# A change to a kernel

A Trainium2 kernel in raw Bass. Each change is traced through the code before it is run; then its result is given, and at the end why.

## The inputs

From the reference program:

~~~python
D_MODEL = 1024
BATCH = 1
SEQ = 256
DEPTH = 1
MEM_LEN = 256
NSA_HEAD_DIM = 64
NSA_WIDTH = D_MODEL // 2
NSA_HEADS = NSA_WIDTH // NSA_HEAD_DIM
NSA_KV_GROUPS = 2
NSA_Q_PER_KV = NSA_HEADS // NSA_KV_GROUPS
CMP_BLOCK = 32
CMP_STRIDE = 16
CMP_HIDDEN = 2 * NSA_HEAD_DIM
SLC_BLOCK = 64
SLC_TOPN = 16
SLC_QBLOCK = 64
WIN = 512
WIN_QBLOCK = 128
FORCE_SCORE = 1e4
HG_DK = 128
HG_DV = HG_DK
HG_HEADS = (D_MODEL - NSA_WIDTH) // HG_DK
HG_CHUNK = 64
XA_HEADS = 4
XA_HEAD_DIM = D_MODEL // XA_HEADS
PEER_HEADS = 8
PEER_NKEYS = 128
PEER_N_EXPERTS = PEER_NKEYS * PEER_NKEYS
PEER_DKEY = 128
PEER_TOPK = 16
PEER_TOKEN_BLOCK = 128
IN_SPLITS = (NSA_WIDTH,) + (NSA_KV_GROUPS * NSA_HEAD_DIM,) * 6 + (NSA_HEADS * 3,) + (HG_HEADS * HG_DK, HG_HEADS * HG_DK, HG_HEADS * HG_DV, HG_HEADS * HG_DV)
IN_COLS = sum(IN_SPLITS)
LN_EPS = 1e-5
NEG_INF = -1e30
DEEPNORM_ALPHA = (2.0 * DEPTH) ** 0.25
DEEPNORM_BETA = (8.0 * DEPTH) ** -0.25
_drawn_inputs = setup_inputs
def setup_inputs(seed: int = 0) -> dict:
    key = jax.random.key(seed)
    ks = jax.random.split(key, 18)
    def nrm(k, shape, scale):
        return jax.random.normal(k, shape, jnp.float32) * scale
    D = D_MODEL
    return {
        'x': nrm(ks[0], (BATCH, SEQ, D), 1.0),
        'mem': nrm(ks[1], (BATCH, MEM_LEN, D), 1.0),
        'w_in': nrm(ks[2], (DEPTH, D, IN_COLS), D ** -0.5),
        'cmp_pos': nrm(ks[3], (DEPTH, 2, CMP_BLOCK, NSA_HEAD_DIM), 0.1),
        'cmp_w1': nrm(ks[4], (DEPTH, 2, CMP_BLOCK * NSA_HEAD_DIM, CMP_HIDDEN), (CMP_BLOCK * NSA_HEAD_DIM) ** -0.5),
        'cmp_w2': nrm(ks[5], (DEPTH, 2, CMP_HIDDEN, NSA_HEAD_DIM), CMP_HIDDEN ** -0.5),
        'hgrn_lb_logits': nrm(ks[6], (DEPTH + 1, HG_HEADS, HG_DK), 0.5),
        'hgrn_norm_w': 1.0 + nrm(ks[7], (DEPTH, HG_HEADS, HG_DV), 0.02),
        'w_out': nrm(ks[8], (DEPTH, D, D), D ** -0.5 * DEEPNORM_BETA),
        'xa_wq': nrm(ks[9], (DEPTH, D, D), D ** -0.5),
        'xa_wkv': nrm(ks[10], (DEPTH, D, 2 * D), D ** -0.5),
        'xa_wo': nrm(ks[11], (DEPTH, D, D), D ** -0.5 * DEEPNORM_BETA),
        'peer_wq': nrm(ks[12], (DEPTH, D, PEER_HEADS * PEER_DKEY), D ** -0.5),
        'peer_subkeys': nrm(ks[13], (DEPTH, PEER_HEADS, 2, PEER_NKEYS, PEER_DKEY // 2), (PEER_DKEY // 2) ** -0.5),
        'peer_down': nrm(ks[14], (DEPTH, PEER_N_EXPERTS, D), D ** -0.5),
        'peer_up': nrm(ks[15], (DEPTH, PEER_N_EXPERTS, D), DEEPNORM_BETA),
        'ln_g': 1.0 + nrm(ks[16], (DEPTH, 3, D), 0.02),
        'ln_b': nrm(ks[17], (DEPTH, 3, D), 0.02),
    }
def setup_inputs(seed=0):
    import zlib
    import numpy as np
    out = dict(_drawn_inputs(seed))
    spreads = {}
    factors = {'hgrn_norm_w': 3.239}
    for name, (base, spread) in spreads.items():
        noise = np.random.default_rng([zlib.crc32(name.encode()), seed]).standard_normal(out[name].shape)
        drawn = base * np.exp(spread * noise) if base else spread * noise
        out[name] = jnp.asarray(drawn.astype(out[name].dtype))
    for name, factor in factors.items():
        out[name] = (out[name] * factor).astype(out[name].dtype)
    return out
~~~

## The kernel

This version passes the check below. Parts that the changes do not touch are left out, as marked.

~~~python
import numpy as np
import concourse.bass as bass
import concourse.mybir as mybir
FP32 = mybir.dt.float32
F32R = mybir.dt.float32r
BF16 = mybir.dt.bfloat16
F16 = mybir.dt.float16
U32 = mybir.dt.uint32
U16 = mybir.dt.uint16
ACT = mybir.ActivationFunctionType
ALU = mybir.AluOpType
AX = mybir.AxisListType
P = 128
D = 1024
S = 256
NT = S // P
KD = D // P
HD = 64
NH = 8
G = 2
REP = NH // G
CB, CS = 32, 16
NC = (S - CB) // CS + 1
HH = 4
XH = 4
PH = 8
# ... lines 27 to 29 left out
ALPHA = 2.0 ** 0.25
EPS = 1e-5
VG = 2 * P + 3 * NH
RUNS = [("kc", "T", 0, 1), ("vc", "T", 0, 1), ("ks", "T", 0, 1), ("kw", "T", 0, 1), ("q", "T", 0, 4),
# ... lines 34 to 41 stand in the diff
        at.setdefault(name, len(tiles))
        for i in range(i0, i0 + count):
# ... lines 44 to 51 stand in the diff
                cols = VG if name == "vg" else 512
                per = D // cols
                k = 0
                while k < KD:
                    m = min(per, KD - k)
                    tiles.append((name, kind, i, k, m, cols, k == 0, k + m == KD, use))
                    k += m
                use += NT
    return tiles, at, use
TILES, AT, USES = plan()
N1 = len(TILES)
DEPTH = 4
EARLY = 8
LAST = 4
RING = 5
GATE_SCALE = 2.0 ** 15
HALF = E_TILES // 2
TOK = 8
# ... lines 70 to 84 stand in the diff
        if first:
            for t in range(1 if kind == "T" else NT):
                home = {("wo", 0): 2, ("wo", 1): 4, ("xo", 1): 4}.get((name, i))
                where.append((use + t) % 2 if home is None else home + t)
    before = [max((v for v in range(u) if where[v] == where[u]), default=None) for u in range(len(where))]
    return where, before
BANK, BEFORE = banks()
FIRST_HALVES = [n for n, (name, *_, last, use) in enumerate(TILES) if name in VECTOR_READS and last]
UNITS = []
for pair in range(REP // 2):
    UNITS += [(b, pair, t) for b in range(2) for t in range(NT)] + [(2, pair, 0)]
XU = len(UNITS)
def order():
    out = []
    n = 0
    def gemm(k):
        nonlocal n
        for _ in range(k):
            out.append(("gemm", n))
            if AT["hf"] <= n < AT["hf"] + HH:
                out.append(("decay", n - AT["hf"]))
            n += 1
# ... lines 107 to 120 left out
    last = XU - 1
# ... lines 122 to 155 left out
    joint = range(n, n + JOINT)
# ... lines 157 to 163 left out
    assert n == AT["xq"]
    gemm(AT["xq"] - n)
    for stage in range(XH + 2):
        first = n
        bare(1)
        if 0 <= stage - 1 < XH:
            out.append(("cross_weigh", stage - 1))
        bare(1 if stage < XH else 0)
# ... lines 172 to 191 stand in the diff
def slots():
    held, count, before, arrived = {}, [0] * EARLY, [], []
    for n in range(ALL):
        q = slot(n)
        before.append(held.get(q))
        held[q] = n
        count[q] += 16 if n else 0
# ... lines 199 to 204 stand in the diff
    for j in range(E_TILES):
        out.append(("down", j))
        if j == 30:
            out.append(("softmax", 0))
        if j >= 22 and j % 2 == 0 and (j - 22) // 2 < DECODE:
            out.append(("decode", (j - 22) // 2))
        if j == 44:
            out.append(("index", 0))
# ... lines 213 to 228 left out
class Steps:
    def __init__(self, engine, semaphore):
        self.engine, self.semaphore, self.count = engine, semaphore, 0
# ... lines 232 to 235 left out
    def wait(self, count=None):
        self.engine.wait_ge(self.semaphore, self.count if count is None else count)
def build(nc, a):
    from contextlib import ExitStack
    ctx = ExitStack()
    with ctx:
        base = -(-nc.sbuf_base // 32) * 32
        place = {"at": base}
        def sb(name, shape, dt=FP32, at=None):
            size = int(np.prod(shape[1:])) * {FP32: 4, F32R: 4, BF16: 2, F16: 2, U32: 4}[dt]
            size = -(-size // 32) * 32
            where = place["at"] if at is None else at
            if at is None:
                place["at"] += size
            return nc.alloc_sbuf_tensor_at(name, shape, dt, offset=where)
        def ps(name, shape, dt=FP32):
            return ctx.enter_context(nc.psum_tensor(name, shape, dt))
        def sem(name):
            return ctx.enter_context(nc.semaphore(name))
        ident = sb("ident", [P, P])
# ... lines 256 to 258 left out
        b_hi = sb("b_hi", [P, KD, S], F32R)
        b_lo = sb("b_lo", [P, KD, S], F32R)
        hi = [sb(f"hi{i}", [P, D], F32R) for i in range(DEPTH)]
        raw, lo = [], []
# ... lines 263 to 302 left out
        act_at = place["at"]
        place["at"] += 1024
        assert place["at"] <= nc.sbuf_usable_end, place["at"] - nc.sbuf_usable_end
        ln_last = sb("ln_last", [P, 2, D], at=B_at)
        act_hi_at = (late_at, late_at + 2048, B_at + 8192, B_at + 9216)
        act_lo_at = (late_at + 1024, act_at, B_at + 10240, B_at + 11264)
        a_hi = [sb(f"act_hi{i}", [P, S], F32R, at=act_hi_at[i]) for i in range(4)]
        a_lo = [sb(f"act_lo{i}", [P, S], F32R, at=act_lo_at[i]) for i in range(4)]
# ... lines 311 to 318 stand in the diff
        xT = sb("xT", [P, KD, S], at=xk_at)
        xq_at = place["at"]
        xq = sb("xq", [P, KD, S])
        memT = sb("memT", [P, KD, S], at=xq_at)
        xv_at = place["at"]
        xv = sb("xv", [P, NT, D])
# ... lines 325 to 361 left out
        oh = sb("oh", [P, NT, 512], at=hq_at)
# ... lines 363 to 374 left out
        mv = sb("mv", [P, NT, 2])
# ... lines 376 to 378 left out
        qryT = sb("qryT", [P, PH, S], at=xk_at)
# ... lines 380 to 384 left out
        psG = [ps(f"psG{i}", [P, 512]) for i in range(2)]
        psS = ps("psS", [P, 1024])
        psT = ps("psT", [P, 1024])
        psO = ps("psO", [P, 1024])
        psM = psO[:, 512:1024]
        bank = (psG[0][:], psG[1][:], psO[:, 0:512], psO[:, 512:1024], psS[:, 0:512], psS[:, 512:1024])
        raw_in = [sem(f"raw_in{i}") for i in range(EARLY)]
        hi_done, lo_done, lo_pool, tile_used = sem("hi_done"), sem("lo_done"), sem("lo_pool"), sem("tile_used")
        x_in = [sem(f"x_in{i}") for i in range(4)]
        first_in = [sem(f"first_in{i}") for i in range(2)]
        first_hi, first_lo = sem("first_hi"), sem("first_lo")
        mem_in, const_in, comp_in = sem("mem_in"), sem("const_in"), sem("comp_in")
        rec_in, xtok_in, subk_in, ln_in = sem("rec_in"), sem("xtok_in"), sem("subk_in"), sem("ln_in")
        shift_in, out_done = sem("shift_in"), sem("out_done")
        mask_in, w1_in, norm_in = sem("mask_in"), sem("w1_in"), sem("norm_in")
        split_hi, split_lo = sem("split_hi"), sem("split_lo")
        act_took, dve_took = sem("act_took"), sem("dve_took")
        took = (act_took, dve_took)
        blocks_ready, hidden_done, parts_ready, hidden_out, tanh_done, gelu_ready = (
            sem("blocks_ready"), sem("hidden_done"), sem("parts_ready"), sem("hidden_out"), sem("tanh_done"),
            sem("gelu_ready"))
        cmp_done, cmp_out = sem("cmp_done"), sem("cmp_out")
        s_done, max_done, exp_done, weighed, turned, probsT_ready, pv_done = (
            sem("s_done"), sem("max_done"), sem("exp_done"), sem("weighed"), sem("turned"), sem("probsT_ready"),
            sem("pv_done"))
        pair_hi, pair_lo = sem("pair_hi"), sem("pair_lo")
        lb_exp, lb_max = sem("lb_exp"), sem("lb_max")
        att_zero, decay_ready, level_done, level_merged, factors_ready = (
            sem("att_zero"), sem("decay_ready"), sem("level_done"), sem("level_merged"), sem("factors_ready"))
        off_ready, read_done, read_out_ready, var_ready, std_ready, rec_ready = (
            sem("off_ready"), sem("read_done"), sem("read_out_ready"), sem("var_ready"), sem("std_ready"),
            sem("rec_ready"))
        turn_done, turn_hi, turn_lo = sem("turn_done"), sem("turn_hi"), sem("turn_lo")
        norm_ready, half_ready = sem("norm_ready"), sem("half_ready")
        cross_scored, cross_max, cross_exp, cross_weighed, cross_turned, cross_probsT, cross_valued = (
# ... lines 420 to 426 stand in the diff
        one_ready, gates_done, gated = (
            sem("one_ready"), sem("gates_done"), sem("gated"))
        act_hi, act_lo = sem("act_hi"), sem("act_lo")
        dve_step, silu_ready = sem("dve_step"), sem("silu_ready")
        first_half, third_quarter = sem("first_half"), sem("third_quarter")
        block = ctx.enter_context(nc.Block())
        def unit(u):
# ... lines 434 to 439 stand in the diff
            return columns.rearrange("p (n b l) -> p n b l", b=2, l=L)[:, :, 1, :]
        def cross_half(h):
            return slice(h % 2 * 512, h % 2 * 512 + 512)
        @block.sync
        def _(sp):
            for i in range(4):
                part = slice(2 * i, 2 * i + 2)
                sp.dma_start(xT[:, part, :], a["xT"][:, part, :]).then_inc(x_in[i], 16)
                if i % 2 == 0:
                    half = slice(i * D // 4, (i + 2) * D // 4)
                    sp.dma_start(raw[0][:, half], a["w_stream"][0][:, half]).then_inc(first_in[i // 2], 16)
            for n in range(1, ALL):
                if SLOT_BEFORE[n] is not None:
                    sp.wait_ge(tile_used, SLOT_BEFORE[n] + 1)
                src = a["w_stream"][n] if n < DOWN else a["down"][n - DOWN] if n < UP else a["up"][n - UP]
                sp.dma_start(raw[slot(n)][:], src).then_inc(raw_in[slot(n)], 16)
                if 3 <= n < 7:
                    kv, part = (n - 3) // 2, slice((n - 3) % 2 * CB // 4, ((n - 3) % 2 + 1) * CB // 4)
                    sp.dma_start(w1[:, kv, part, :], a["w1"][:, kv, part, :]).then_inc(w1_in, 16)
                if n == 16:
                    sp.dma_start(memT[:], a["memT"]).then_inc(mem_in, 16)
            for t in range(NT):
                for c, ready in ((0, half_ready), (1, norm_ready)):
                    cols = slice(c * 512, (c + 1) * 512)
                    sp.wait_ge(ready, 2 * NT + t + 1)
                    sp.dma_start(a["out"][t * P:(t + 1) * P, cols], x2[:, t, cols]).then_inc(out_done, 16)
            sp.wait_ge(out_done, 16 * 2 * NT)
        @block.gpsimd
        def _(pool):
# ... lines 469 to 475 left out
            pool.wait_ge(act_took, 2)
# ... lines 477 to 484 left out
            for i, name in enumerate(("ln_g", "ln_b")):
                pool.dma_start(ln_gb[:, i, :], a[name][0:1, :].broadcast_to([P, D])).then_inc(ln_in, 16)
            pool.wait_ge(norm_ready, NT)
            for i, name in enumerate(("ln_g", "ln_b")):
                pool.dma_start(ln_gb[:, i, :], a[name][1:2, :].broadcast_to([P, D])).then_inc(ln_in, 16)
            pool.dma_start(subk[:], a["subk"]).then_inc(subk_in, 16)
            for dst, name in ((iota16, "iota16"), (iota, "iota")):
# ... lines 492 to 498 stand in the diff
                pool.dma_start(ln_last[:, i, :], a[name][2:3, :].broadcast_to([P, D])).then_inc(ln_in, 16)
        @block.scalar
# ... lines 501 to 509 stand in the diff
                    return
                act.wait_ge(tile_used, n + 1)
                if kind == "T":
                    src = psG[use % 2][:, 0:S]
# ... lines 514 to 521 stand in the diff
                    act.activation(dst, src, ACT.Copy).then_inc(act_took, 1)
                    return
                for t in range(NT):
                    src = bank[BANK[use + t]]
                    if name == "mv" and i == 0 and t == 0:
                        act.wait_ge(silu_ready, NT)
                    if name == "vg":
                        act.activation(vg[:, t, 0:2 * P], src[:, 0:2 * P], ACT.Copy)
                        act.activation(vg[:, t, 2 * P:VG], src[:, 2 * P:VG], ACT.Tanh, scale=0.5).then_inc(act_took, 1)
                    elif name == "hv":
                        act.activation(hv[:, t, :], src, ACT.Copy).then_inc(act_took, 1)
                    elif name == "hg":
                        act.activation(hg[:, t, :], src, ACT.Copy)
                        act.activation(hg_t[:, t, :], src, ACT.Tanh, scale=0.5).then_inc(act_took, 1)
                    else:
                        act.activation(xv[:, t, i * 512:(i + 1) * 512], src, ACT.Copy).then_inc(act_took, 1)
            def exp_unit(u):
# ... lines 539 to 542 left out
                if b == 2:
                    act.activation(probs[:, 0:heads * NC], cmp_s[:, :, :].rearrange("p h n -> p (h n)"), ACT.Exp)\
                        .then_inc(exp_done, 1)
                    return
                for r in range(heads):
                    last = act.activation(probs[:, r * S:r * S + keys], psS[:, r * S:r * S + keys], ACT.Exp,
# ... lines 549 to 561 left out
            def cross_exps(h):
# ... lines 563 to 567 left out
                for t in range(NT):
                    at = h % 2 * 512 + t * S
                    last = act.activation(probs[:, at:at + S], psS[:, at:at + S], ACT.Exp,
# ... lines 571 to 580 left out
            for i in range(4):
                part = slice(2 * i, 2 * i + 2)
                act.wait_ge(x_in[i], 16)
                act.activation(o_hi[:, part, :], xT[:, part, :], ACT.Copy).then_inc(split_hi, 1)
                if i % 2 == 0:
                    half = slice(i * D // 4, (i + 2) * D // 4)
# ... lines 587 to 591 left out
            for what, i in ORDER:
                if what in ("gemm", "bare"):
                    take(i)
                    split(i + DEPTH)
                    if i == AT["hv"]:
                        act.wait_ge(mem_in, 16)
                        act.activation(b_hi[:], memT[:], ACT.Copy).then_inc(split_hi, 1)
# ... lines 599 to 601 left out
                elif what == "hidden":
                    act.wait_ge(hidden_done, 1)
                    act.activation(parts[:], psM[:, 0:P], ACT.Copy).then_inc(parts_ready, 1)
                elif what == "gelu":
                    act.wait_ge(hidden_done, 2)
                    act.activation(hx[:], psM[:, P:P + 2 * G * NC], ACT.Copy).then_inc(hidden_out, 1)
                    act.wait_ge(hidden_out, 2)
                    act.activation(hy[:], hy[:], ACT.Tanh, scale=(2 / np.pi) ** 0.5).then_inc(tanh_done, 1)
                elif what == "compressed":
                    act.wait_ge(cmp_done, 1)
                    act.activation(kcmp[:], psM[:, 192:192 + NC], ACT.Copy)
                    act.activation(vcmp[:], psM[0:NC, 256:256 + P], ACT.Copy).then_inc(cmp_out, 1)
# ... lines 614 to 616 left out
                    take_probsT(i)
                elif what == "gather":
                    act.wait_ge(pv_done, 5 * (i + 1))
                    act.activation(pair_of(i)[0], psO[:, 0:512].rearrange("p (j n) -> p j n", n=S), ACT.Copy)\
# ... lines 621 to 626 stand in the diff
                    cross_take(i)
                elif what == "cross_values":
                    act.wait_ge(cross_valued, i + 1)
                    act.activation(b_hi[:, 2 * i:2 * i + 2, :], psO[:, cross_half(i)].rearrange("p (k c) -> p k c", c=S),
                                   ACT.Copy).then_inc(cross_hi, 1)
                elif what == "level" and i[0] == 8:
                    act.wait_ge(level_done, 17)
                    act.activation(att_off[:], psM, ACT.Copy).then_inc(off_ready, 1)
                elif what == "read_out":
                    act.wait_ge(read_done, i + 1)
                    act.activation(oh[:, i, :], psO[:, i * 512:(i + 1) * 512], ACT.Copy).then_inc(read_out_ready, 1)
                elif what == "route":
                    for u in range(i * NT, (i + 1) * NT):
                        act.wait_ge(score_done, u + 1)
                        act.activation(route_s[:, u % NT * PH + i, :],
                                       (psO, psS)[u % 4 // 2][:, u % 2 * 512:u % 2 * 512 + S], ACT.Copy)\
                            .then_inc(score_out, 1)
# ... lines 644 to 646 left out
                elif what == "norm":
                    w, t = i
                    act.wait_ge(var_ready, 3 + w * NT + t)
                    act.activation(std[:, t, 0:1], mv[:, t, 1:2], ACT.Sqrt).then_inc(std_ready, 1)
                elif what == "turn":
                    t = i % 2
                    dst = o_hi if i < 4 else b_hi
# ... lines 654 to 661 stand in the diff
                if what == "down":
                    act.wait_ge(tile_used, DOWN + j + 1)
                    act.activation(H[:, j, :], psG[j % 2][:, 0:S], ACT.Gelu).then_inc(h_out, 1)
                    split(DOWN + j + DEPTH)
# ... lines 666 to 668 left out
                elif what == "index":
                    act.wait_ge(index_done, 3)
                    act.activation(g_hi[:], psO[:, 2 * S:3 * S], ACT.Copy, scale=GATE_SCALE).then_inc(index_out, 1)
# ... lines 672 to 674 left out
                elif what == "act":
# ... lines 676 to 679 left out
                    if j >= 4:
                        act.wait_ge(tile_used, UP + j - 3)
                    act.activation(a_hi[j % 4][:], H[:, j, :], ACT.Copy).then_inc(act_hi, 1)
                elif what == "up" and j + DEPTH < E_TILES:
                    split(UP + j + DEPTH)
# ... lines 685 to 687 left out
        @block.vector
        def _(dve):
            step = Steps(dve, dve_step)
            def rest(n):
# ... lines 692 to 698 stand in the diff
                if not last:
                    return
                src, dst = (x_tok, x1) if name == "wo" else (x1, x2)
                if name == "wo" and i == 0:
                    dve.wait_ge(xtok_in, 16)
                for t in tokens:
                    if t == 0:
                        dve.wait_ge(first_half, FIRST_HALVES.index(n) + 1)
                    else:
                        dve.wait_ge(tile_used, n + 1)
                    z = dst[:, t, i * 512:(i + 1) * 512]
                    dve.scalar_tensor_tensor(out=z, in0=src[:, t, i * 512:(i + 1) * 512], scalar=ALPHA,
                                             in1=bank[BANK[use + t]], op0=ALU.mult, op1=ALU.add)\
                        .then_inc(dve_took, 1)
                    dve.wait_ge(dve_took, TAKEN[use + t][1])
                    step(dve.bn_stats(stats[:, t, i, :], z))
# ... lines 715 to 812 left out
            for i in range(4):
                part = slice(2 * i, 2 * i + 2)
# ... lines 815 to 817 left out
                if i % 2 == 0:
                    half = slice(i * D // 4, (i + 2) * D // 4)
# ... lines 820 to 825 left out
            def route(h):
# ... lines 827 to 863 left out
            for what, i in ORDER:
# ... lines 865 to 871 left out
                elif what == "blocks":
# ... lines 873 to 880 left out
                    for kv in range(2):
                        for g in range(G):
                            src = kcp[:, kv, g, :]
                            src = bass.AP(tensor=src.tensor, offset=src.offset,
                                          ap=[list(src.ap[0]), [2, CB // 2], [CS, NC]])
                            last = dve.tensor_tensor(blk[:, kv, :, g * NC:(g + 1) * NC], src,
# ... lines 887 to 978 left out
                elif what == "rms":
# ... lines 980 to 989 left out
                    step(dve.tensor_tensor(oh[:, i, :], oh[:, i, :], hg[:, i, :], ALU.mult))
# ... lines 991 to 994 left out
                elif what == "turn_lo":
                    t = i % 2
                    dst, rounded = (o_lo, o_hi) if i < 4 else (b_lo, b_hi)
# ... lines 998 to 1010 stand in the diff
            step.wait()
            step(dve.tensor_copy(gate_z[:], chosen_s[:, :, 0]))
            step(dve.tensor_scalar(picked_ab[:, 0, :], picked_p[:], 4, None, ALU.logical_shift_right))
            step(dve.tensor_scalar(picked_ab[:, 1, :], picked_p[:], 15, None, ALU.bitwise_and))
            step.wait()
            dve.tensor_tensor(chosen_s[:], chosen_s[:], gate_z[:].unsqueeze(2).broadcast_to([P, PH * NT, TOPK]),
                              ALU.subtract).then_inc(shifted, 1)
# ... lines 1018 to 1022 left out
            def decode(i):
                c, first = i // 4, i // 2 % 2 * PH
# ... lines 1025 to 1052 left out
            def one_hot(g):
                half, t0, s = g // GROUPS, g % GROUPS * TOK, g % 2
# ... lines 1055 to 1068 left out
            def apply_gates(g):
                half, t0, s = g // GROUPS, g % GROUPS * TOK, g % 2
# ... lines 1071 to 1098 left out
            for t in range(NT):
                if t == 0:
                    dve.wait_ge(first_half, len(FIRST_HALVES) + 1)
                for c in range(2):
                    if t == 1:
                        dve.wait_ge((third_quarter, tile_used)[c], (1, N1 + 2 * E_TILES - LAST + 1)[c])
# ... lines 1105 to 1114 left out
        def _(pe):
            def three(out, hi_l, lo_l, hi_r, lo_r, start, stop):
                pe.matmul(out, hi_l, hi_r, start=start, stop=False)
                pe.matmul(out, hi_l, lo_r, start=False, stop=False)
                return pe.matmul(out, lo_l, hi_r, start=False, stop=stop)
            def lo_wait(n):
                if POOL_FROM <= n < POOL_TO:
                    pe.wait_ge(lo_pool, n - POOL_FROM + 1)
                else:
                    pe.wait_ge(lo_done, n + 1 if n < POOL_FROM else n + 1 - (POOL_TO - POOL_FROM))
            def gemm(n):
                name, kind, i, k0, m, cols, first, last, use = TILES[n]
                act_hi_t, act_lo_t = (b_hi, b_lo) if name in ("mk", "mv", "xo", "pq") else (o_hi, o_lo)
                if n:
                    lo_wait(n)
                if name == "mk" and i == 0:
                    pe.wait_ge(split_lo, 5)
# ... lines 1132 to 1139 stand in the diff
                    for u in range(use, use + (1 if kind == "T" else NT)):
                        if BEFORE[u] is not None:
                            v, count = TAKEN[BEFORE[u]]
                            pe.wait_ge(took[v], count)
                    if BANK[use] == 2:
# ... lines 1145 to 1154 stand in the diff
                    for k in range(KD):
                        if turned_in and k % 4 == 0:
                            pe.wait_ge(turn_lo, turned_in - 1 + k // 4)
                        if n == 0 and k % 4 == 0:
# ... lines 1159 to 1161 left out
                        mm = three(psG[use % 2][:, 0:S], wh[:, k, :], wl[:, k, :], act_hi_t[:, k, :],
                                   act_lo_t[:, k, :], k == 0, k == KD - 1)
                else:
                    for t in range(NT):
                        if turned_in:
                            pe.wait_ge(turn_lo, t + 1)
                        for kk in range(m):
                            cut = slice(kk * cols, (kk + 1) * cols)
                            k = k0 + kk
                            left_hi, left_lo = (p_hi, p_lo) if name == "wo" and k < 2 else (act_hi_t, act_lo_t)
                            mm = three(bank[BANK[use + t]][:, 0:cols], left_hi[:, k, t * P:(t + 1) * P],
                                       left_lo[:, k, t * P:(t + 1) * P], hi[s][:, cut], lo[slot(n)][:, cut],
                                       k == 0, k == KD - 1)
# ... lines 1175 to 1196 stand in the diff
                    pe.wait_ge(const_in, 16 * 5)
                    pe.wait_ge(act_took, TAKEN[TILES[AT["vg"]][8] + 1][1])
                if b == 2:
                    pe.wait_ge(cmp_out, 1)
                    pe.wait_ge(exp_done, u)
                    for tj in range(NT * 2):
                        for group in range(G):
                            rows, col = slice(group * HD, (group + 1) * HD), group * 512 + tj * 16
# ... lines 1205 to 1208 left out
                if u:
                    pe.wait_ge(exp_done, u)
# ... lines 1211 to 1236 left out
            def values(u):
                b, g, t, heads, keys = unit(u)
                pe.wait_ge(probsT_ready, u + 1)
                first = u % (XU // 2) == 0
# ... lines 1241 to 1269 left out
            def cross_probs(h):
# ... lines 1271 to 1278 left out
                mm.then_inc(cross_turned, 1)
            def cross_values(h):
                pe.wait_ge(cross_probsT, h + 1)
                if h >= 2:
                    pe.wait_ge(cross_lo, h - 1)
                turned_probs = probsT[:, cross_half(h)].rearrange("p (t k n) -> p t k n", t=NT, k=2)
                for d in range(2):
                    at = h % 2 * 512 + d * S
                    for kb in range(2):
                        mm = pe.matmul(psO[:, at:at + S].rearrange("p (t n) -> p t n", t=NT),
                                       xv[:, kb, (2 * h + d) * P:(2 * h + d + 1) * P], turned_probs[:, :, kb, :],
                                       start=kb == 0, stop=kb == 1)
                mm.then_inc(cross_valued, 1)
            for what, i in ORDER:
# ... lines 1293 to 1299 stand in the diff
                    for m in range(CB // 4):
                        for q in range(4):
                            kv, k = q // 2, q % 2 * CB // 4 + m
                            mm = pe.matmul(psM[32 * q:32 * (q + 1), 0:P], blk[:, kv, k, :], w1[:, kv, k, :],
# ... lines 1304 to 1367 left out
                elif what == "route":
                    if i == 0:
                        pe.wait_ge(subk_in, 48)
                        pe.wait_ge(cross_lo, XH)
                    pe.wait_ge(act_took, TAKEN[TILES[AT["pq"] + i][8]][1])
                    for u in range(i * NT, (i + 1) * NT):
                        if u >= 4:
                            pe.wait_ge(score_out, u - 3)
                        t = u % NT
                        pe.matmul((psO, psS)[u % 4 // 2][:, u % 2 * 512:u % 2 * 512 + S],
                                  qryT[:, i, t * P:(t + 1) * P], subk[:, i, :], start=True, stop=True)\
                            .then_inc(score_done, 1)
                elif what == "turn":
                    t = i % 2
# ... lines 1382 to 1389 stand in the diff
                    elif i in (4, 5):
                        pe.wait_ge(half_ready, i - 1)
                        pe.wait_ge(cross_lo, XH)
                    for k in range(KD) if i >= 2 else range(KD // 2, KD):
# ... lines 1394 to 1403 stand in the diff
                n = DOWN + j
# ... lines 1405 to 1411 stand in the diff
                               k == 0, k == KD - 1)
                mm.then_inc(tile_used, 1)
            def gates(g):
                s = g % 2
# ... lines 1416 to 1424 left out
                mm.then_inc(gates_done, 1)
            def last(j0):
                for t in range(NT):
                    cut = slice(t * P, (t + 1) * P)
# ... lines 1429 to 1435 stand in the diff
                            for left, right, sp in ((a_hi[j % 4], hi[s], False), (a_hi[j % 4], lo[slot(n)], False),
                                                    (a_lo[j % 4], hi[s], stop)):
                                for c in columns:
                                    mm = pe.matmul((psS, psT)[t][:, c * 512:(c + 1) * 512], left[:, cut],
                                                   right[:, c * 512:(c + 1) * 512], start=False, stop=sp)
                        mm.then_inc(first_half if t == 0 else third_quarter if columns == (0,) else tile_used, 1)
            def up(j):
# ... lines 1443 to 1449 stand in the diff
                                            (a_lo[j % 4], hi[s], False)):
                        for c in range(2):
                            mm = pe.matmul((psS, psT)[t][:, c * 512:(c + 1) * 512], left[:, cut],
                                           right[:, c * 512:(c + 1) * 512], start=st, stop=False)
                mm.then_inc(tile_used, 1)
            for what, j in TABLE_ORDER:
# ... lines 1456 to 1463 left out
                elif what == "index":
                    pe.wait_ge(gate_ready, 1)
                    pe.wait_ge(score_out, PH * NT)
                    for q in range(3):
                        for t in range(NT):
                            src = (chosen[:, 0], chosen[:, 1], chosen_s[:])[q]
# ... lines 1470 to 1474 left out
def stream(w_in, w_out, xa_wq, xa_wkv, xa_wo, peer_wq):
# ... lines 1476 to 1478 left out
    wo = np.concatenate([w_out[:512].reshape(G, REP, HD, D).transpose(1, 0, 2, 3).reshape(512, D), w_out[512:]])
# ... lines 1480 to 1483 left out
    for n, (name, kind, i, k0, m, cols, first, last, use) in enumerate(TILES):
# ... lines 1485 to 1541 left out
~~~

## The check

Each version is built for the chip and then run in the instruction-level simulator with its race detector on. The run must end, and the outputs must be finite and agree with the reference within bounds. A version can fail by a data race, a semaphore race, a deadlock, NaN or inf, wrong values, a read of memory that it has not written, or a refusal by the build. The simulator fills memory that was never written with NaN and refuses most reads of bytes that still belong to an earlier tile.

## Change 1, to the kernel above

~~~diff
--- before.py
+++ after.py
@@ -34,8 +34,9 @@
         ("vg", "R", 0, 1), ("hq", "T", 0, HH), ("hf", "T", 0, HH), ("hv", "R", 0, 1), ("hg", "R", 0, 1),
         ("mk", "T", 0, KD), ("mv", "R", 0, 1), ("wo", "R", 0, 2), ("mv", "R", 1, 1), ("xq", "T", 0, KD),
         ("xo", "R", 0, 2), ("pq", "T", 0, KD)]
-CROSS_TILES = [(0, 0), (1, 0), (0, 2), (0, 4), (0, 6), (1, 2), (1, 4), (1, 6)]
-JOINT = 3
+OUTPUT_TILES = {"wo": [(0, 0), (0, 2), (1, 0), (1, 2), (0, 4), (0, 6), (1, 4), (1, 6)],
+                "xo": [(0, 0), (1, 0), (0, 2), (0, 4), (0, 6), (1, 2), (1, 4), (1, 6)]}
+JOINT, CROSS_JOINT, AHEAD = 3, 6, 4
 def plan():
     tiles, at, use = [], {}, 0
     for name, kind, i0, count in RUNS:
@@ -44,8 +45,8 @@
             if kind == "T":
                 tiles.append((name, kind, i, 0, KD, P, True, True, use))
                 use += 1
-            elif name == "xo":
-                for half, k in CROSS_TILES if i == 0 else ():
+            elif name in OUTPUT_TILES:
+                for half, k in OUTPUT_TILES[name] if i == 0 else ():
                     tiles.append((name, kind, half, k, 2, 512, k == 0, k + 2 == KD, use + half * NT))
                 use += NT
             else:
@@ -70,15 +71,18 @@
 GROUPS = S // TOK
 VECTOR_READS = ("wo", "xo")
 def consumers():
-    count, out = [0, 0], []
+    count, out = 0, []
     for name, kind, i, k0, m, cols, first, last, use in TILES:
         if first:
-            v = int(name in VECTOR_READS)
+            if name in VECTOR_READS:
+                for t in range(NT):
+                    out.append((1, 4 * VECTOR_READS.index(name) + i + 2 * t + 1))
+                continue
             for _ in range(1 if kind == "T" else NT):
-                count[v] += 1
-                out.append((v, count[v]))
-    return out, count
-TAKEN, TAKEN_ALL = consumers()
+                count += 1
+                out.append((0, count))
+    return out
+TAKEN = consumers()
 def banks():
     where = []
     for name, kind, i, k0, m, cols, first, last, use in TILES:
@@ -172,20 +176,25 @@
         out += [("feed_lo", m) for m in range(first, n)]
         out += [(what, stage - lag) for lag, what in ((2, "cross_values"), (1, "cross_probs"), (0, "cross_scores"))
                 if 0 <= stage - lag < XH]
-    gemm(AT["pq"] - JOINT - n)
-    joint = range(n, n + JOINT)
-    n += JOINT
-    out += [("joint", joint[0]), ("norm", (1, 0))] + [("feed", m) for m in joint]
-    out += [("norm", (1, 1)), ("turn", 4), ("turn", 5), ("turn_lo", 4), ("turn_lo", 5)] + [("feed_lo", m) for m in joint]
-    gemm(1)
-    for h in range(PH):
+    assert n == AT["pq"] - CROSS_JOINT
+    joint = range(n, n + CROSS_JOINT)
+    n += CROSS_JOINT
+    out += [("part", (m, 0)) for m in joint]
+    out += [("feed", m) for m in joint[:4]] + [("feed_lo", m) for m in joint[:4]] + [("norm", (1, 0))]
+    out += [("part", (m, 1)) for m in joint[:4]] + [("feed", m) for m in joint[4:]]
+    out += [("turn", 4), ("half", 1), ("turn_lo", 4)] + [("part", (m, 1)) for m in joint[4:]]
+    out += [("feed", n), ("feed", n + 1), ("norm", (1, 1)), ("early", 0), ("turn", 5), ("turn_lo", 5)]
+    out += [("early_take", 0), ("feed", n + 2), ("feed", n + 3), ("early", 1), ("early_take", 1)]
+    n += AHEAD
+    out += [("route", h) for h in range(2)]
+    for h in range(2, PH):
         gemm(min(1, N1 - n))
         out.append(("route", h))
     return out
 ORDER = order()
 DOWN, UP = N1, N1 + E_TILES
 ALL = N1 + 2 * E_TILES
-POOL_FROM, POOL_TO = N1 - 4, N1 + 24
+POOL_FROM, POOL_TO = N1 - 6, N1 + 24
 DECODE = 8
 def slot(n):
     return n % EARLY if n < N1 else (n - N1 + N1 % EARLY) % RING
@@ -199,6 +208,18 @@
         arrived.append(count[q])
     return before, arrived
 SLOT_BEFORE, ARRIVED = slots()
+def hi_slot(n):
+    q = (n - AT["xo"]) % (2 * DEPTH)
+    if AT["xo"] <= n < N1 and q >= DEPTH:
+        return q
+    return n % DEPTH
+def hi_slots():
+    held, before = {q: AT["xo"] - 1 for q in range(DEPTH, 2 * DEPTH)}, []
+    for n in range(ALL):
+        before.append(held.get(hi_slot(n)))
+        held[hi_slot(n)] = n
+    return before
+HI_BEFORE = hi_slots()
 def table_order():
     out = []
     g = 0
@@ -311,8 +332,10 @@
         place["at"] = R_at
         for i in range(RING, EARLY):
             raw_slot(i)
+        o_at = place["at"]
         o_hi = sb("o_hi", [P, KD, S], F32R)
         o_lo = sb("o_lo", [P, KD, S], F32R)
+        hi += [sb(f"hi{DEPTH + i}", [P, D], F32R, at=o_at + i * D * 4) for i in range(DEPTH)]
         ln_gb = sb("ln_gb", [P, 2, D])
         xk_at = place["at"]
         xk = sb("xk", [P, KD, S])
@@ -420,7 +443,7 @@
             sem("cross_scored"), sem("cross_max"), sem("cross_exp"), sem("cross_weighed"), sem("cross_turned"),
             sem("cross_probsT"), sem("cross_valued"))
         cross_hi, cross_lo = sem("cross_hi"), sem("cross_lo")
-        score_done, score_out = sem("score_done"), sem("score_out")
+        score_done, score_out, early_done = sem("score_done"), sem("score_out"), sem("early_done")
         h_out = sem("h_out")
         shifted, gate_exp, gate_ready, index_done, index_out = (
             sem("shifted"), sem("gate_exp"), sem("gate_ready"), sem("index_done"), sem("index_out"))
@@ -434,6 +457,10 @@
             b, pair, t = UNITS[u]
             return b, pair, t, REP if b < 2 else G * NT * 2, P * (t + 1) if b < 2 else NC
         TURNED = (1, 2, 4, 6, 8, 10)
+        def turned_out(i, b):
+            return psG[i][:] if i < 2 else turned_bank(i)[:, b * 512:(b + 1) * 512]
+        def turned_bank(i):
+            return psT if i in (2, 5) else psO
         def pair_of(p):
             return (p_hi[:], p_lo[:]) if p == 0 else (o_hi[:, 2:4, :], o_lo[:, 2:4, :])
         def later_half(columns, L):
@@ -492,7 +519,7 @@
                 pool.dma_start(dst[:], a[name]).then_inc(subk_in, 16)
             for n in range(POOL_FROM, POOL_TO):
                 pool.wait_ge(hi_done, n + 1)
-                pool.tensor_tensor(lo[slot(n)][:], raw[slot(n)][:], hi[n % DEPTH][:].bitcast(FP32), ALU.subtract)\
+                pool.tensor_tensor(lo[slot(n)][:], raw[slot(n)][:], hi[hi_slot(n)][:].bitcast(FP32), ALU.subtract)\
                     .then_inc(lo_pool, 1)
             pool.wait_ge(h_out, E_TILES)
             for i, name in enumerate(("ln_g", "ln_b")):
@@ -501,9 +528,9 @@
         def _(act):
             def split(n):
                 act.wait_ge(raw_in[slot(n)], ARRIVED[n])
-                if n >= DEPTH:
-                    act.wait_ge(tile_used, n - DEPTH + 1)
-                act.activation(hi[n % DEPTH][:], raw[slot(n)][:], ACT.Copy).then_inc(hi_done, 1)
+                if HI_BEFORE[n] is not None:
+                    act.wait_ge(tile_used, HI_BEFORE[n] + 1)
+                act.activation(hi[hi_slot(n)][:], raw[slot(n)][:], ACT.Copy).then_inc(hi_done, 1)
             def take(n):
                 name, kind, i, k0, m, cols, first, last, use = TILES[n]
                 if not last or name in VECTOR_READS:
@@ -514,8 +541,6 @@
                     if name == "hf":
                         act.activation(Fa[:, i * S:(i + 1) * S], src, ACT.Tanh, scale=0.5).then_inc(act_took, 1)
                         return
-                    if name == "pq" and i == 0:
-                        act.wait_ge(cross_turned, XH)
                     dst = {"kc": kvc[:, 0, :], "vc": kvc[:, 1, :], "ks": kT[0][:], "kw": kT[1][:],
                            "q": qT[:, i % REP, :], "hq": hq[:, i % HH, :], "mk": xk[:, i, :], "xq": xq[:, i, :],
                            "pq": qryT[:, i, :]}[name]
@@ -621,6 +646,16 @@
                         .then_inc(pair_hi, 1)
                 elif what == "feed":
                     split(i + DEPTH)
+                elif what == "early_take":
+                    first_use = TILES[AT["pq"]][8]
+                    if i == 0:
+                        act.wait_ge(early_done, 1)
+                        act.wait_ge(cross_turned, XH)
+                        act.activation(qryT[:, 0:AHEAD, 0:P], psG[first_use % 2][:].rearrange("p (k c) -> p k c", c=P), ACT.Copy)
+                    else:
+                        act.wait_ge(tile_used, AT["pq"] + AHEAD)
+                        act.activation(qryT[:, 0:AHEAD, P:S], psG[(first_use + 1) % 2][:].rearrange("p (k c) -> p k c", c=P),
+                                       ACT.Copy).then_inc(act_took, AHEAD)
                 elif what == "cross_scores":
                     cross_exps(i)
                 elif what == "cross_probs":
@@ -654,8 +689,7 @@
                     for b in range(2) if i >= 2 else (1,):
                         act.wait_ge(turn_done, TURNED[i] + (b - 1 if i >= 2 else 0))
                         act.activation(dst[:, 4 * b:4 * b + 4, t * P:(t + 1) * P],
-                                       (psO if i in (2, 4) else (psS, psT)[t])[:, b * 512:(b + 1) * 512].rearrange("p (k c) -> p k c", c=P),
-                                       ACT.Copy).then_inc(turn_hi, 1)
+                                       turned_out(i, b).rearrange("p (k c) -> p k c", c=P), ACT.Copy).then_inc(turn_hi, 1)
             act.wait_ge(const_in, 16 * 5)
             act.activation(warm[:], ident[:, 0:8], ACT.Gelu)
             for what, j in TABLE_ORDER:
@@ -692,7 +726,7 @@
                 if POOL_FROM <= n < POOL_TO or n >= ALL:
                     return
                 dve.wait_ge(hi_done, n + 1)
-                dve.tensor_tensor(lo[slot(n)][:], raw[slot(n)][:], hi[n % DEPTH][:].bitcast(FP32), ALU.subtract)\
+                dve.tensor_tensor(lo[slot(n)][:], raw[slot(n)][:], hi[hi_slot(n)][:].bitcast(FP32), ALU.subtract)\
                     .then_inc(lo_done, 1)
             def add_residual(n, tokens=range(NT)):
                 name, kind, i, k0, m, cols, first, last, use = TILES[n]
@@ -998,13 +1032,16 @@
                     for b in range(2) if i >= 2 else (1,):
                         dve.wait_ge(turn_hi, TURNED[i] + (b - 1 if i >= 2 else 0))
                         dve.tensor_tensor(dst[:, 4 * b:4 * b + 4, t * P:(t + 1) * P],
-                                          (psO if i in (2, 4) else (psS, psT)[t])[:, b * 512:(b + 1) * 512]
-                                          .rearrange("p (k c) -> p k c", c=P),
+                                          turned_out(i, b).rearrange("p (k c) -> p k c", c=P),
                                           rounded[:, 4 * b:4 * b + 4, t * P:(t + 1) * P].bitcast(FP32), ALU.subtract)\
                             .then_inc(turn_lo, 1)
+                elif what == "half":
+                    add_residual(FIRST_HALVES[2], (i,))
                 elif what == "norm":
                     w, t = i
-                    add_residual((AT["wo"] + KD, AT["pq"])[w] - 1, (t,))
+                    for n in FIRST_HALVES[2 * w:2 * w + 2]:
+                        if n >= (AT["wo"] + KD, AT["pq"])[w] - (JOINT, CROSS_JOINT)[w] and (w, t, n) != (1, 1, FIRST_HALVES[2]):
+                            add_residual(n, (t,))
                     step.wait()
                     variance(t, stats, mv)
                     normalize(w, t, (x1, x2)[w][:, t, :], mv, std, rstd, ln_gb)
@@ -1132,8 +1169,8 @@
                 turned_in = 0
                 if name == "wo" and i == 0 and k0 < 4:
                     pe.wait_ge(pair_lo, k0 // 2 + 1)
-                if name in ("xq", "pq") and i == 0 or name == "wo" and (i, k0) == (0, 4):
-                    turned_in = TURNED[2 * ("wo", "xq", "pq").index(name) + 1]
+                if name == "xq" and i == 0 or name == "wo" and (i, k0) == (0, 4):
+                    turned_in = TURNED[2 * ("wo", "xq").index(name) + 1]
                 if name == "xo" and i == 0:
                     pe.wait_ge(cross_lo, k0 // 2 + 1)
                 if first:
@@ -1145,10 +1182,10 @@
                         pe.wait_ge(read_out_ready, NT)
                     if BANK[use] == 4:
                         if name == "wo":
-                            pe.wait_ge(turn_lo, TURNED[1])
+                            pe.wait_ge(exp_done, XU)
                         else:
                             pe.wait_ge(cross_exp, XH)
-                s = n % DEPTH
+                s = hi_slot(n)
                 if kind == "T":
                     wh = hi[s][:].rearrange("p (k c) -> p k c", c=P)
                     wl = lo[slot(n)][:].rearrange("p (k c) -> p k c", c=P)
@@ -1175,22 +1212,40 @@
                         if t == 0 and n in FIRST_HALVES:
                             mm.then_inc(first_half, 1)
                 mm.then_inc(tile_used, 1)
-            def joint(n0):
-                for t in range(NT):
-                    for n in range(n0, n0 + JOINT):
-                        name, kind, i, k0, m, cols, first, last, use = TILES[n]
-                        lo_wait(n)
-                        for kk in range(m):
-                            cut = slice(kk * cols, (kk + 1) * cols)
-                            k = k0 + kk
-                            left_hi, left_lo = (o_hi, o_lo) if name == "wo" else (b_hi, b_lo)
-                            mm = three(bank[BANK[use + t]], left_hi[:, k, t * P:(t + 1) * P],
-                                       left_lo[:, k, t * P:(t + 1) * P], hi[n % DEPTH][:, cut], lo[slot(n)][:, cut],
-                                       k == 0, k == KD - 1)
-                        if t == NT - 1:
-                            mm.then_inc(tile_used, 1)
-                        elif last:
-                            mm.then_inc(first_half, 1)
+            def part(n, t):
+                name, kind, i, k0, m, cols, first, last, use = TILES[n]
+                lo_wait(n)
+                if name == "xo":
+                    pe.wait_ge(cross_lo, k0 // 2 + 1)
+                for kk in range(m):
+                    cut = slice(kk * cols, (kk + 1) * cols)
+                    k = k0 + kk
+                    left_hi, left_lo = (o_hi, o_lo) if name == "wo" else (b_hi, b_lo)
+                    mm = three(bank[BANK[use + t]], left_hi[:, k, t * P:(t + 1) * P],
+                               left_lo[:, k, t * P:(t + 1) * P], hi[hi_slot(n)][:, cut], lo[slot(n)][:, cut],
+                               k == 0, k == KD - 1)
+                if t == NT - 1:
+                    mm.then_inc(tile_used, 1)
+                elif last:
+                    mm.then_inc(first_half, 1)
+            def early(t):
+                first_use = TILES[AT["pq"]][8]
+                pe.wait_ge(dve_took, TAKEN[TILES[AT["xo"]][8] + 1][1])
+                cut = slice(t * P, (t + 1) * P)
+                for i in range(AHEAD):
+                    n = AT["pq"] + i
+                    lo_wait(n)
+                    wh = hi[hi_slot(n)][:].rearrange("p (k c) -> p k c", c=P)
+                    wl = lo[slot(n)][:].rearrange("p (k c) -> p k c", c=P)
+                    for k in range(KD):
+                        if i == 0 and k % 4 == 0:
+                            pe.wait_ge(turn_lo, TURNED[4 + t] - 1 + k // 4)
+                        mm = three(psG[(first_use + t) % 2][:, i * P:(i + 1) * P], wh[:, k, :], wl[:, k, :],
+                                   b_hi[:, k, cut], b_lo[:, k, cut], k == 0, k == KD - 1)
+                    if t == 1:
+                        mm.then_inc(tile_used, 1)
+                if t == 0:
+                    mm.then_inc(early_done, 1)
             def scores(u):
                 b, g, t, heads, keys = unit(u)
                 if u == 0:
@@ -1293,7 +1348,13 @@
                 if what in ("gemm", "bare"):
                     gemm(i)
                 elif what == "joint":
-                    joint(i)
+                    for t in range(NT):
+                        for m in range(i, i + JOINT):
+                            part(m, t)
+                elif what == "part":
+                    part(*i)
+                elif what == "early":
+                    early(i)
                 elif what == "hidden":
                     pe.wait_ge(blocks_ready, 1)
                     pe.wait_ge(w1_in, 16 * 4)
@@ -1382,8 +1443,7 @@
                     if i < 2:
                         pe.wait_ge(rec_ready, i + 1)
                     if i == 0:
-                        pe.wait_ge(exp_done, XU)
-                        pe.wait_ge(probsT_ready, XU)
+                        pe.wait_ge(act_took, TAKEN[TILES[AT["mv"]][8] + 1][1])
                     elif i in (2, 3):
                         pe.wait_ge(half_ready, i - 1)
                         pe.wait_ge(turn_lo, TURNED[i - 2])
@@ -1394,10 +1454,11 @@
                         if i >= 2 and k == KD // 2:
                             pe.wait_ge(norm_ready, i - 1)
                         if i < 2:
-                            src = oh[:, t, k % 4 * P:(k % 4 + 1) * P]
+                            src, out = oh[:, t, k % 4 * P:(k % 4 + 1) * P], psG[t][:, k % 4 * P:(k % 4 + 1) * P]
                         else:
                             src = (x1, x2)[i // 2 - 1][:, t, k * P:(k + 1) * P]
-                        mm = pe.transpose((psO if i in (2, 4) else (psS, psT)[t])[:, k * P:(k + 1) * P], src, ident[:])
+                            out = turned_bank(i)[:, k * P:(k + 1) * P]
+                        mm = pe.transpose(out, src, ident[:])
                         if k % 4 == 3:
                             mm.then_inc(turn_done, 1)
             def down(j):
@@ -1405,7 +1466,7 @@
                 lo_wait(n)
                 if j >= 2:
                     pe.wait_ge(h_out, j - 1)
-                wh = hi[n % DEPTH][:].rearrange("p (k c) -> p k c", c=P)
+                wh = hi[hi_slot(n)][:].rearrange("p (k c) -> p k c", c=P)
                 wl = lo[slot(n)][:].rearrange("p (k c) -> p k c", c=P)
                 for k in range(KD):
                     mm = three(psG[j % 2][:, 0:S], wh[:, k, :], wl[:, k, :], b_hi[:, k, :], b_lo[:, k, :],
@@ -1429,7 +1490,7 @@
                     for columns in ((0, 1),) if t == 0 else ((0,), (1,)):
                         for j in range(j0, E_TILES):
                             n = UP + j
-                            s = n % DEPTH
+                            s = hi_slot(n)
                             lo_wait(n)
                             pe.wait_ge(act_lo, j + 1)
                             stop = j == E_TILES - 1
@@ -1443,7 +1504,7 @@
                 n = UP + j
                 lo_wait(n)
                 pe.wait_ge(act_lo, j + 1)
-                s = n % DEPTH
+                s = hi_slot(n)
                 for t in range(NT):
                     cut = slice(t * P, (t + 1) * P)
                     for left, right, st in ((a_hi[j % 4], hi[s], j == 0), (a_hi[j % 4], lo[slot(n)], False),
~~~

### Trace

1. The hunks in order.
   - Constants and `plan`: wo is now streamed (0,0),(0,2),(1,0),(1,2),(0,4),(0,6),(1,4),(1,6). xo keeps its order.
   - `consumers`: explicit `dve_took` values for wo and xo.
   - `order`: six xo tiles become `part`s, with new `half`, `early` and `early_take`. `POOL_FROM` drops by 2.
   - `hi_slot`: four extra hi buffers laid over o_hi/o_lo.
   - `early_done`: a new semaphore. `turned_out`/`turned_bank`: turns 0 and 1 go to psG, 2 and 5 to psT, 3 and 4 to psO.
   - Pool, ACT, DVE and PE use `hi_slot`. ACT loses the pq0 `cross_turned` wait and gains `early_take`.
   - `norm` chooses residual tiles. The bank 4 wait and the turn 0 wait change. `part` and `early` are added on PE.

2. Do the `dve_took` numbers match the DVE's order? `4 * VECTOR_READS.index(name) + i + 2 * t + 1` gives wo t0: 1, 2; wo t1: 3, 4; xo t0: 5, 6; xo t1: 7, 8. With `JOINT` 3 the wo joint holds tiles 5, 6, 7, that is (0,6),(1,4),(1,6). Both last tiles (5 and 7) satisfy `n >= AT["wo"]+8-3`, so norm (0,0) makes 1, 2 and norm (0,1) makes 3, 4. For xo, norm (1,0) makes 5, 6; `half` makes 7; norm (1,1) skips `FIRST_HALVES[2]` and makes 8. The numbers agree. `out` is indexed by use: half 0's first tile precedes half 1's in both lists, so the indices agree too.

3. Do `first_half` and `tile_used` still count in order? `part(m,0)` adds to `first_half` on (0,6) then (1,6), giving 3 and 4. `part(m,1)` adds to `tile_used` for xo2..5, then, after turn 4, for xo6 and xo7: ascending. `early(1)` adds one for each of pq0..3, and `early_take` waits for `AT["pq"] + AHEAD`. Exact.

4. Is every tile split before use, without a cycle? `feed(m)` splits m+4. The bare tiles are 10 (xq 8, xo 2), so the assertion `n == AT["pq"] - 6` holds. xo0,1 feed xo4,5. `joint[:4]` (xo2..5) feed xo6, xo7, pq0, pq1, with `feed_lo` on DVE; pq2 is N1-6, exactly the new `POOL_FROM`. `joint[4:]` feed pq2,3; then pq4,5; then pq6,7. pq4..7 run as gemms ahead of routes 2..5 and feed DOWN0..3. `hi_done` stays monotone.
   On ACT, splitting pq2 waits for xo2's `tile_used`, which PE gives in `part(xo2,1)`, before turn 4. Splitting pq6 needs xo6, which PE runs after turn 4, while ACT asks only after turn 5. No cycle.

5. Can hi4..7 clobber o_hi or o_lo? They cover 4 × 4096 = 16384 bytes; o_hi and o_lo are 8192 each, adjacent. `held` starts at `AT["xo"] - 1`, so the first write waits `tile_used >= AT["xo"]`: all xq matmuls, the last readers of o_hi/o_lo, are complete. DVE's reads of o_hi precede those matmuls through `turn_lo`. xo reads b_hi. pq4 in slot 4 waits for xo4+1; DOWN tiles use slots 0..3, where `HI_BEFORE` names the true holder.
   Could other overlays lie there? subk and the iotas are loaded once `norm_ready` is NT, before xq finishes with o_hi, so laying them there would already have conflicted. The placement of route's result buffers is in left-out lines; nothing printed puts them on o_at.

6. Turns 0 and 1 in psG. PE waits `act_took` for mv0's second use, so both banks are drained. Each turn writes 512 columns through `k % 4`, and ACT and DVE read the same bank through `turned_out`. The next psG matmul is mv1, after wo (0,4), which waits `turn_lo` 1 and 2. The old `probsT_ready` wait guarded psT, which turns 0 and 1 no longer touch. wo half 1 starts psS at tile 2 and now waits `exp_done, XU`: the last scores there have been read. Tile 1 already needs `pair_lo` 2, hence all values, so the wait can be met. Where turn 0 stands relative to mv0 in `order` is left out.

7. xo `part`s and b_hi. Turn 4 rewrites b_hi columns 0:128 while `part(m,1)` reads columns 128:256: disjoint. All `part(m,0)` precede turn 4 on PE, and the Trainium skill's TensorE page states matmuls start and complete in program order. Turn 5 rewrites 128:256 after the last `part(m,1)`. `part` waits `cross_lo >= k0//2+1`, which covers its k pair.

8. Banks at the end. Turn 4 takes psO after `cross_lo` is 4; turn 5 takes psT, whose probabilities were taken before `cross_values` ran. `early(t)` takes psG after `dve_took` 7, so 5 and 7, both xo half 0 reads, are done. It waits `turn_lo` 7, 8 and then 9, 10 per k half: `TURNED[4]-1+k//4`, `TURNED[5]-1+k//4`. Four groups share a bank, each with its own start. Does a later start destroy an earlier group? The skill's PSUM page says the start clears bits, not data, and each group is finished before the next opens, so the sums survive.

9. `early_take` replaces four `take`s. The copy has shape [128, 4, 128] on both sides. The second adds `AHEAD` = 4 to `act_took`, so pq0..3 reach base+1..base+4 together; pq4 waits for pq2's base+3, pq5 for base+4. The first copy carries no increment, but ACT's queue is strict FIFO and the second copy's completion follows it. An increment of 4 on a compute instruction is unusual: the skill's overview speaks of compute increments by 1. No wait here needs an intermediate value and every waiter uses ≥. Whether the builder objects is not shown. qryT lies on xk; the `cross_turned, XH` wait moved into `early_take(0)`, ahead of the first write.

10. Routes after `early`. u = 0, 1 write psO, last read as turn 4's output; PE has passed `turn_lo` 8. u = 2, 3 write psS, last read by residuals 6 and 8; turn 5 waited on norms that follow both. psT's turn 5 reads end before `early(1)` passes `turn_lo` 10, ahead of any `up`.

11. Weighing: counts, splits, banks and aliases close. The riskiest access is ACT's write of hi4 over o_hi, closed by `act.wait_ge(tile_used, HI_BEFORE[n] + 1)` with the seed `AT["xo"] - 1`. Residual doubt lies in the increment of 4 and in unprinted overlays. The forecast is a pass.

Verdict before the run: it passes the check (chance of passing: 77 in 100).

### Result

The version passed the check.

## Why change 1 passed

A near version failed with a data race:

~~~text
RaceCondition: Single-core race (core 0)
READ(b_lo_53) without proper synchronization with prior op WRITE(b_lo_53) which is DVE instruction #261, but this READ is only synchronized with DVE instructions through #259.
Prior Instruction I-3305 : DVE TensorTensor wait:S[cross_hi]>=3 out=[dt.float32r@b_lo_53_set+1024:[[2048, 128], [1, 512]]] in=[dt.float32@psO_set:[[1024, 128], [1, 512]], dt.float32@b_hi_52_set+1024:[[2048, 128], [1, 512]]] op=AluOpType.subtract  update:S[cross_lo]++1
[cut]
~~~

From that version to this one:

~~~diff
--- before.py
+++ after.py
@@ -654,8 +654,7 @@
                         act.activation(qryT[:, 0:AHEAD, 0:P], psG[first_use % 2][:].rearrange("p (k c) -> p k c", c=P), ACT.Copy)
                     else:
-                        for h in range(AHEAD):
-                            act.wait_ge(tile_used, AT["pq"] + h + 1)
-                            act.activation(qryT[:, h, P:S], psG[(first_use + 1) % 2][:, h * P:(h + 1) * P], ACT.Copy)\
-                                .then_inc(act_took, 1)
+                        act.wait_ge(tile_used, AT["pq"] + AHEAD)
+                        act.activation(qryT[:, 0:AHEAD, P:S], psG[(first_use + 1) % 2][:].rearrange("p (k c) -> p k c", c=P),
+                                       ACT.Copy).then_inc(act_took, AHEAD)
                 elif what == "cross_scores":
                     cross_exps(i)
@@ -1217,4 +1216,6 @@
                 name, kind, i, k0, m, cols, first, last, use = TILES[n]
                 lo_wait(n)
+                if name == "xo":
+                    pe.wait_ge(cross_lo, k0 // 2 + 1)
                 for kk in range(m):
                     cut = slice(kk * cols, (kk + 1) * cols)
~~~

The place most easily broken is b_lo under the new `part` calls. Cross-attention fills b_hi and b_lo pair by pair, and each DVE subtraction raises `cross_lo`. In the old order only the last three xo tiles, (1,2), (1,4) and (1,6), ran through `joint`, which had no such wait. They were protected because `gemm` had already run (0,6) with `pe.wait_ge(cross_lo, k0 // 2 + 1)`, that is, `cross_lo` 4. `CROSS_JOINT` = 6 moves (0,2), (0,4) and (0,6) out of `gemm` as well. Only (0,0) and (1,0) remain there, and they need only 1.

`part` therefore carries its own `pe.wait_ge(cross_lo, k0 // 2 + 1)`. The near version lacks it. Its message names a DVE write that waited `cross_hi` >= 3 and wrote b_lo from element 1024, which at 256 per k is k = 4 and 5, and reports a read synchronized only through #259 while the write is #261. The reader is likely tile (0,4); its wait would be `cross_lo` 3. The rule, stated by the message, is that a read must be ordered after the write it depends on. The other differing hunk merges the `early_take` copies and does not touch b_lo.

The trace in hindsight. The forecast was right. Step 7 decided it: it names the `cross_lo` wait in `part` and says that it covers the k pair, which is exactly the line the near version lacks. Step 11 ranked the write of hi4 over o_hi as riskier. Step 5 rested partly on unprinted placements, and step 6 left the position of turn 0 open because `order` is cut there. The pass settles step 9's doubt about `.then_inc(act_took, AHEAD)` for the build and simulator; a chip was not run.

To carry over. When tiles move from a routine that waits for its operands to one that does not, recount which earlier wait covered each moved tile and require that the new path still meets it.
